# A change to a kernel

A Trainium2 kernel in raw Bass. Each change is traced through the code before it is run; then its result is given, and at the end why.

## The inputs

From the reference program:

~~~python
D_MODEL = 1024
BATCH = 1
SEQ = 512
DEPTH = 1
CHUNK = 64
EPS = 1e-6
D_RNN = 1024
RNN_BLOCKS = 8
RNN_BW = D_RNN // RNN_BLOCKS
CONV_W = 4
RG_C = 8.0
GLA_HEADS = 4
GLA_DK = 128
GLA_DV = 256
GLA_RANK = 16
GLA_TAU = 16.0
N_EXPERTS = 128
TOP_K = 8
D_EXPERT = 256
D_SHARED = 256
ROUTED_SCALE = 2.5
MOE_BLOCK = 64
IN_SPLITS = (D_RNN, D_RNN, GLA_HEADS * GLA_DK, GLA_HEADS * GLA_DK, GLA_HEADS * GLA_DV, GLA_HEADS * GLA_DV, GLA_RANK, D_MODEL, D_MODEL)
N_IN = 2 * D_RNN + 2 * GLA_HEADS * GLA_DK + 2 * GLA_HEADS * GLA_DV + GLA_RANK + 2 * D_MODEL
kernel_name = 'hybrid_rglru_gla_moe_adaln_encoder'
_drawn_inputs = setup_inputs
def setup_inputs(seed: int = 0) -> dict:
    key = jax.random.key(seed)
    ks = jax.random.split(key, 32)
    L, D = DEPTH, D_MODEL
    def nrm(k, shape, scale):
        return jax.random.normal(k, shape, jnp.float32) * scale
    def gain(k, shape):
        return 1.0 + 0.02 * jax.random.normal(k, shape, jnp.float32)
    a_pow = jax.random.uniform(ks[12], (L, D_RNN), jnp.float32, minval=0.9, maxval=0.999)
    a0 = a_pow ** (1.0 / RG_C)
    rg_lambda = jnp.log(a0) - jnp.log1p(-a0)
    return {
        'x': nrm(ks[0], (BATCH, SEQ, D), 1.0),
        'c': nrm(ks[1], (BATCH, D), 1.0),
        'ada_w': nrm(ks[2], (L, D, 6 * D), 0.5 * D ** -0.5),
        'ada_b': nrm(ks[3], (L, 6 * D), 0.02),
        'norm1_g': gain(ks[4], (L, D)),
        'w_in': nrm(ks[5], (L, D, N_IN), D ** -0.5),
        'conv_w': nrm(ks[6], (L, CONV_W, D_RNN), CONV_W ** -0.5),
        'conv_b': nrm(ks[7], (L, D_RNN), 0.02),
        'rg_wa': nrm(ks[8], (L, RNN_BLOCKS, RNN_BW, RNN_BW), RNN_BW ** -0.5),
        'rg_ba': nrm(ks[9], (L, D_RNN), 0.02),
        'rg_wx': nrm(ks[10], (L, RNN_BLOCKS, RNN_BW, RNN_BW), RNN_BW ** -0.5),
        'rg_bx': nrm(ks[11], (L, D_RNN), 0.02),
        'rg_lambda': rg_lambda,
        'gla_w_up': nrm(ks[13], (L, GLA_RANK, GLA_HEADS * GLA_DK), GLA_RANK ** -0.5),
        'gla_b_up': nrm(ks[14], (L, GLA_HEADS * GLA_DK), 0.02),
        'gla_norm_g': gain(ks[15], (L, GLA_HEADS, GLA_DV)),
        'w_branch_a': nrm(ks[16], (L, D_RNN, D), D_RNN ** -0.5),
        'w_branch_b': nrm(ks[17], (L, GLA_HEADS * GLA_DV, D), (GLA_HEADS * GLA_DV) ** -0.5),
        'w_out': nrm(ks[18], (L, D, D), D ** -0.5),
        'norm2_g': gain(ks[19], (L, D)),
        'router_w': nrm(ks[20], (L, D, N_EXPERTS), D ** -0.5),
        'router_b': nrm(ks[21], (L, N_EXPERTS), 0.01),
        'exp_w_gu': nrm(ks[22], (L, N_EXPERTS, D, 2 * D_EXPERT), D ** -0.5),
        'exp_w_down': nrm(ks[23], (L, N_EXPERTS, D_EXPERT, D), D_EXPERT ** -0.5),
        'shared_w_gu': nrm(ks[24], (L, D, 2 * D_SHARED), D ** -0.5),
        'shared_w_down': nrm(ks[25], (L, D_SHARED, D), D_SHARED ** -0.5),
        'final_g': gain(ks[26], (D,)),
    }
def setup_inputs(seed=0):
    import zlib
    import numpy as np
    out = dict(_drawn_inputs(seed))
    spreads = {}
    factors = {'norm1_g': 3.348,
     'rg_ba': 49.061,
     'rg_bx': 37.958,
     'gla_b_up': 7.915,
     'gla_norm_g': 22.325,
     'final_g': 7.63,
     'conv_b': 4.903,
     'norm2_g': 6.638,
     'router_b': 4.176}
    for name, (base, spread) in spreads.items():
        noise = np.random.default_rng([zlib.crc32(name.encode()), seed]).standard_normal(out[name].shape)
        drawn = base * np.exp(spread * noise) if base else spread * noise
        out[name] = __import__('jax').numpy.asarray(drawn.astype(out[name].dtype))
    for name, factor in factors.items():
        out[name] = (out[name] * factor).astype(out[name].dtype)
    return out
~~~

## The kernel

This version passes the check below. Parts that the changes do not touch are left out, as marked.

~~~python
from contextlib import ExitStack
import concourse.bass as bass
from concourse import mybir
ALU = mybir.AluOpType
ACT = mybir.ActivationFunctionType
F32 = mybir.dt.float32
F32R = mybir.dt.float32r
BF16 = mybir.dt.bfloat16
U32 = mybir.dt.uint32
AX_X = mybir.AxisListType.X
P = 128
T = 512
TT = T // P
D = 1024
KT = D // P
NC = 512
CHUNK = 64
NCHUNK = T // CHUNK
HEADS = 4
DK = 128
DV = 256
# ... lines 22 to 24 left out
RG_C = 8.0
EPS = 1e-6
# ... lines 27 to 40 stand in the diff
W_RX, W_RG, W_Q, W_K, W_V, W_OG, W_LR, W_GA, W_GB = 0, 1024, 2048, 2560, 3072, 4096, 5120, 5136, 6160
ADA_AFTER = {("yb", 0): (4, 5), ("ga", 0): (6,), ("ya", 0): (7,), ("ga", 1): (8, 9), ("out", 0): (10, 11)}
PIECES = 4
PK = KT // PIECES
# ... lines 45 to 86 left out
def layer_program(nc, x, c, ada_w, ada_b, norm1_g, w_in, conv_w, conv_b, rg_wa, rg_ba, rg_wx, rg_bx,
# ... lines 88 to 90 left out
    J = {name: n for n, (name, _) in enumerate(jobs)}
    emptied_by = [engine for _, engine in jobs]
    emptied_n = [emptied_by[:n + 1].count(emptied_by[n]) for n in range(len(jobs))]
    with ExitStack() as ctx:
        def sb(name, shape, dt=F32, where=ctx):
            return where.enter_context(nc.sbuf_tensor(name, shape, dt))
        def sem(name):
            return ctx.enter_context(nc.semaphore(name))
        psum = ctx.enter_context(nc.psum_tensor("psum", [P, BANKS, NC], F32))
# ... lines 100 to 106 left out
        iota_row = sb("iota_row", [P, P])
        block_start = sb("block_start", [P, TABLE])
# ... lines 109 to 111 left out
        rstd = sb("rstd", [P, 8])
        mods = sb("mods", [P, 8, NC])
# ... lines 114 to 124 stand in the diff
        scale_w = sb("scale_w", [P, 2, KT, NC], F32, scale_place)
        scale_place.close()
        w_hi = sb("w_hi", [P, SPLITS, PK, NC], F32R, mix)
        w_lo = sb("w_lo", [P, SPLITS, PK, NC], F32R, mix)
# ... lines 129 to 163 left out
        later = sb("later", [P, P], F32, mix)
        in_chunk = sb("in_chunk", [P, 2], F32, mix)
        state = tmp_tok[:, :, :].rearrange("p s (h v) -> p s h v", h=HEADS)
# ... lines 167 to 192 stand in the diff
        sel = sb("sel", [P, TT, E], F32, moe)
        slot = sb("slot", [P, TT, E], F32, moe)
        mask = sb("mask", [P, TT, E], F32, moe)
# ... lines 196 to 215 stand in the diff
        xg_more = router[:].rearrange("p k e -> p (k e)"), mods[:, 0:2].rearrange("p a n -> p (a n)")
# ... lines 217 to 227 stand in the diff
        dve_emptied = sem("dve_emptied")
        act_own = sem("act_own")
# ... lines 230 to 273 left out
        u2_out = [sem(f"u2_out{s}") for s in range(2)]
        fg_in = sem("fg_in")
# ... lines 276 to 284 left out
        rel_ready = sem("rel_ready")
        pick_ready = sem("pick_ready")
        idx_psum = sem("idx_psum")
        idx_ready = sem("idx_ready")
# ... lines 289 to 301 stand in the diff
        hT_ready = sem("hT_ready")
        y_psum = sem("y_psum")
# ... lines 304 to 310 stand in the diff
        w_ready = sem("w_ready")
# ... lines 312 to 314 left out
        slots_in = [[sem(f"slots_in{t}_{g}") for g in range(SUM_GROUPS)] for t in range(TT)]
# ... lines 316 to 318 left out
        def bank(name):
            return psum[:, J[name] % BANKS, :]
        def wait_job(eng, name):
            eng.wait_ge(job_done, J[name] + 1)
        def wait_emptied(eng, name):
            n = J[name]
            eng.wait_ge(act_emptied if emptied_by[n] == "act" else dve_emptied, emptied_n[n])
# ... lines 326 to 331 left out
            def settle(self):
                self.eng.wait_ge(self.s, self.n)
# ... lines 334 to 348 left out
        S = {name: n for n, name in enumerate(split_names)}
# ... lines 350 to 359 left out
        def split_hi(act, name, pieces=range(PIECES)):
# ... lines 361 to 370 left out
        def split_lo(dve, name, pieces=range(PIECES)):
            for p in pieces:
                at = place_of(name, p)
                dve.wait_ge(hi_ready, PIECES * S[name] + p + 1)
                dve.tensor_tensor(w_lo[:, at], raw(p), w_hi[:, at].bitcast(F32), ALU.subtract).then_inc(pieces_done, 1)
        expert_gu = exp_w_gu[0].rearrange("e (p k) f -> e p k f", k=KT)
        expert_dn = exp_w_down[0].rearrange("e (p j) n -> e p j n", j=2)
        slot_rows = [slot_dram[t * TILE_SLOTS:t * TILE_SLOTS + P * TOP_K].rearrange("(p r) d -> p r d", r=TOP_K) for t in range(TT)]
# ... lines 379 to 387 stand in the diff
        IDX = J["table"] % BANKS
        X0, GU, HT, Y0 = [(IDX + n) % BANKS for n in BANK_STEPS]
        moe_bank = lambda n: psum[:, n, :]
        def live_blocks(eng, ask=True):
            live_n = eng.value_load(live_count[0:1, 0:1], min_val=1, max_val=MOE_BLOCKS)
            with eng.Fori(0, SPANS) as span:
                with eng.If(live_n > span * (SPAN * UNROLL)):
                    with eng.Fori(0, SPAN) as group:
                        i = span * SPAN + group
                        for s in range(UNROLL):
                            b = i * UNROLL + s
                            if not ask:
                                yield i, s, b
                                continue
                            with eng.If(live_n > b):
                                yield i, s, b
                    eng.nop()
        block = ctx.enter_context(nc.Block())
        @block.sync
        def _(sp):
# ... lines 408 to 422 left out
            for n, (name, src) in enumerate(chunks):
                for p in range(PIECES):
                    if n:
                        sp.wait_ge(pieces_done, PIECES * (n - 1) + p + 1)
                    else:
# ... lines 428 to 474 stand in the diff
                if t == 3:
# ... lines 476 to 483 left out
        def _(pool):
            count = Own(pool, pool_own)
            def own(ins):
                count(ins)
                count.settle()
# ... lines 489 to 500 left out
            own(pool.affine_select(ident[:], ident[:], [[-1, P]], ALU.not_equal, 1.0, base=0, channel_multiplier=1))
            own(pool.affine_select(later[:], later[:], [[-1, P]], ALU.is_gt, 0.0, base=0, channel_multiplier=1))
            own(pool.affine_select(tri[:], tri[:], [[1, P]], ALU.is_gt, 0.0, base=0, channel_multiplier=-1))
            own(pool.memset(in_chunk[0:CHUNK, 0:1], 1.0))
            own(pool.memset(in_chunk[CHUNK:P, 1:2], 1.0))
            own(pool.iota(iota_row[:], [[1, P]], base=1, channel_multiplier=0, allow_small_or_imprecise_dtypes=True))
            own(pool.iota(block_start[:], [[P, TABLE]], base=0, channel_multiplier=0, allow_small_or_imprecise_dtypes=True))
            own(pool.memset(later[CHUNK:P, 0:CHUNK], 0.0))
            pool.nop().then_inc(consts_ready, 1)
            pool.wait_ge(row_sum, 3)
            pool.memset(wlr_lo.bitcast(F32), 0.0).then_inc(lr_zero, 1)
            wait_job(pool, ("out", 1, TT - 1))
            pool.memset(xg[:], 0.0).then_inc(xg_zero, 1)
            own(pool.iota(tok_cols[:, :, 0:1], [[0, TT], [0, 1]], base=0, channel_multiplier=1, allow_small_or_imprecise_dtypes=True))
            own(pool.iota(tok_cols[:, :, 1:2], [[P, TT], [0, 1]], base=-NO_ROW, channel_multiplier=0, allow_small_or_imprecise_dtypes=True))
            pool.nop().then_inc(xg_zero, 1)
# ... lines 517 to 535 left out
            def step(n):
                if not isinstance(n, int) or n > 0:
                    pool.wait_ge(step_done, n)
                pool.tensor_tensor(step_word[:], ones[0:1, 0:1], ones[0:1, 0:1], ALU.mult).then_inc(step_done, 1)
            def gather(n, s, at):
                pool.wait_ge(idx_ready, n + 1)
                step(at)
                pool.indirect_dma_start(rows_of(s), None, u2_dram, bass.IndirectOffsetOnAxis(row_idx[:, s], 0),
                                        bounds_check=T - 1, oob_is_err=False).then_inc(gathered[s], 16)
# ... lines 545 to 553 stand in the diff
                pool.indirect_dma_start(slot_dram, bass.IndirectOffsetOnAxis(add_idx[:, s % 2], 0), y_rows[:, s % 2], None,
                                        bounds_check=TT * TILE_SLOTS - 1, oob_is_err=False).then_inc(scattered[s % 2], 16)
        @block.scalar
        def _(act):
# ... lines 558 to 757 left out
            keep_turned(2)
# ... lines 759 to 814 stand in the diff
                act.activation(y_rows[:, s % 2], psum[:, Y0:Y0 + 2, :].rearrange("p g n -> p (g n)"), ACT.Copy, scale=row_w[:, s % 2:s % 2 + 1]).then_inc(y_ready, 1)
            for t in range(TT):
                act.wait_ge(h2_res, t + 1)
                act.activation(tmp_tok[:, 0], x_tok[:, t], ACT.Square, accum_out=stat[:, t:t + 1]).then_inc(sums3, 1)
                act.wait_ge(sums3, t + 1)
                act.activation(rstd[:, t:t + 1], stat[:, t:t + 1], ACT.Sqrt, bias=eps[:], scale=1.0 / D).then_inc(roots3, 1)
        @block.vector
        def _(dve):
# ... lines 823 to 1114 left out
            def shared_up(j):
                wait_job(dve, ("sgu", 2 * j + 1))
                wait_emptied(dve, ("sgu", 2 * j))
                tt(shT[:, j], sgate[:, j], bank(("sgu", 2 * j + 1)), ALU.mult).then_inc(dve_emptied, 1)
# ... lines 1119 to 1124 left out
            own.settle()
            ts(w_sum[:], w_sum[:], ROUTED_SCALE, None, ALU.mult).then_inc(w_part, 1)
# ... lines 1127 to 1135 stand in the diff
            dve.tensor_copy(slot[:].rearrange("p t e -> p (t e)"), bank("pos")).then_inc(dve_emptied, 1)
# ... lines 1137 to 1242 stand in the diff
                stt(row_w[:, s % 2:s % 2 + 1], got[:, s, 2:3], got[:, s, 3:4], got[:, s, 4:5], ALU.add, ALU.add).then_inc(w_ready, 1)
                dve.wait_ge(scattered[s % 2], (2 * i + s // 2) * 16 + 16)
                stt(add_idx[:, s % 2], row_idx[:, s], float(TOP_K), got[:, s, 5:6], ALU.mult, ALU.add).then_inc(add_ready, 1)
# ... lines 1246 to 1256 stand in the diff
                own.settle()
                stt(x_tok[:, t], x_tok[:, t], rstd[:, t:t + 1], row_a[:], ALU.mult, ALU.mult).then_inc(out_ready, 1)
            dve.wait_ge(fg_in, 16)
            for t in range(TT):
                rows = slots_of(t)
# ... lines 1262 to 1279 left out
        def _(pe):
# ... lines 1281 to 1439 left out
            def shared_product(t, ks):
                at = (t // 2 + 2 * (t % 2)) * P
                if ks[0] == 0:
# ... lines 1443 to 1450 stand in the diff
                wait_emptied(pe, ("u2T", t, 1))
                for k in range(KT):
                    mm = pe.matmul(bank("router")[:, t * E:(t + 1) * E], u2T[:, k, t * P:(t + 1) * P], router[:, k], start=(k == 0), stop=(k == KT - 1))
# ... lines 1454 to 1471 left out
            for t in range(TT):
                for i in range(t + 1):
                    mm = pe.matmul(bank("pos")[:, t * E:(t + 1) * E], tri[:] if i == t else ones_b[:], mask_b[:, i], start=(i == 0), stop=(i == t))
# ... lines 1475 to 1478 left out
            product("bstart_row", lambda k: nb_rep[:], lambda k: tri[:], dst=bank("bstart_row")[:, 0:E], tiles=1)
            shared_product(0, range(6, KT - 1))
            pe.wait_ge(over_ready, 1)
            product("table", lambda k: ones_b[:, 0:1], lambda k: over[:], dst=bank("table")[0:1, 0:TABLE], tiles=1)
# ... lines 1483 to 1493 stand in the diff
                if not isinstance(n, int) or n:
                    pe.wait_ge(xT_ready, n)
# ... lines 1496 to 1513 stand in the diff
            shared_product(2, range(3))
            find(1)
# ... lines 1516 to 1519 left out
            wait_emptied(pe, "bstart_row")
            turn_rows(0, 0, 16)
            shared_product(3, range(7))
# ... lines 1523 to 1549 stand in the diff
            pe.wait_ge(xT_ready, live_n + 2)
            pe.wait_ge(idx_ready, live_n + AHEAD)
            pe.wait_ge(h_ready, live_n + 1)
            pe.wait_ge(dve_emptied, emptied_by.count("dve"))
# ... lines 1554 to 1572 left out
def kernel(**inputs):
# ... lines 1574 to 1579 left out
    for name in _INS:
        a = _np.ascontiguousarray(inputs[name])
        arrays[f"in_{name}"] = a
        args.append(nc.dram_tensor(f"in_{name}", a.shape, _mybir.dt.from_np(a.dtype), kind="ExternalInput").ap())
# ... lines 1584 to 1587 left out
~~~

## The check

Each version is built for the chip and then run in the instruction-level simulator with its race detector on. The run must end, and the outputs must be finite and agree with the reference within bounds. A version can fail by a data race, a semaphore race, a deadlock, NaN or inf, wrong values, a read of memory that it has not written, or a refusal by the build. The simulator fills memory that was never written with NaN and refuses most reads of bytes that still belong to an earlier tile.

## Change 1, to the kernel above

~~~diff
--- before.py
+++ after.py
@@ -27,14 +27,19 @@
 E = 128
 TOP_K = 8
 DE = 256
-MOE_BLOCKS = (T * TOP_K - E) // P + E
+STREAMS = 2
+W = P // STREAMS
+PARTS = (T * TOP_K - E) // W + E
+MOE_BLOCKS = -(-PARTS // STREAMS)
 UNROLL, SPAN = 4, 4
 SPANS = -(-MOE_BLOCKS // (UNROLL * SPAN))
 AHEAD = 4
+STEPS = SPANS * SPAN * UNROLL + 2 * UNROLL
+STAGES = 3
 BANK_STEPS = 5, 7, 1, 2
 TILE_SLOTS = P * TOP_K + TOP_K
 NO_ROW = 2 * T
-TABLE = SPANS * SPAN * UNROLL + 2 * UNROLL
+TABLE = STREAMS * STEPS
 SUM_GROUPS = 4
 ROUTED_SCALE = 2.5
 BANKS = 8
@@ -114,11 +119,8 @@
         g2_row = mods[:, 6:8, :].rearrange("p a b -> p (a b)")
         row_a = sb("row_a", [P, D])
         tmp_tok = sb("tmp_tok", [P, 2, D])
-        ring_place = ExitStack()
-        ring = sb("ring", [P, 2, KT, NC], F32, ring_place)
-        ring_place.close()
-        gu_hi = sb("gu_hi", [P, 2, KT, 2 * DE], F32R)
         mix = ExitStack()
+        ring = sb("ring", [P, 2, KT, NC], F32, mix)
         uT_hi = sb("uT_hi", [P, KT, T], F32R, mix)
         uT_lo = sb("uT_lo", [P, KT, T], F32R, mix)
         scale_place = ExitStack()
@@ -167,26 +169,23 @@
         CW, CB, BA, BX, LAM, GN, AB, N1, CC = 0, 32, 40, 48, 56, 64, 72, 88, 96
         mix.close()
         moe = ExitStack()
-        lo_place = ExitStack()
-        slots_b = sb("slots_b", [P, TOP_K, D], F32, lo_place)
-        lo_place.close()
-        gu_lo = sb("gu_lo", [P, 2, KT, 2 * DE], F32R, moe)
-        raw_second = slots_b[:, TOP_K // 2:].rearrange("p k (a n) -> p (k a) n", a=2)
-        raw_place = ExitStack()
-        slots_c = sb("slots_c", [P, TOP_K, D], F32, raw_place)
-        raw_place.close()
-        gu_raw = sb("gu_raw", [P, KT, 2 * DE], F32, moe)
-        w_dn = sb("w_dn", [P, 3, 2, D], F32, moe)
+        slots_place = ExitStack()
+        slots = sb("slots", [P, 3, TOP_K, D], F32, slots_place)
+        slots_place.close()
+        stage = sb("stage", [P, STAGES, 6, D], F32, moe)
+        w_now = sb("w_now", [P, STREAMS, 6, D], F32, moe)
+        gu_part = lambda q, k: w_now[:, q, k // 2, (k % 2) * NC:(k % 2 + 1) * NC]
+        dn_part = lambda q, j, g: w_now[:, q, 4 + j, g * NC:(g + 1) * NC]
         u2T = ring[:, 1]
-        sgu_w = w_dn[:, 1:3].rearrange("p o j (a n) -> p (o j a) n", a=2)
-        xT_hi = sb("xT_hi", [P, 2, KT, P], F32R, moe)
-        xT_lo = sb("xT_lo", [P, 2, KT, P], F32R, moe)
+        sgu_w = ring[:, 0]
+        xT = sb("xT", [P, 2, KT, P], F32, moe)
+        square = xT[:, 0].rearrange("p k n -> p (k n)")
+        w_left = xT[:, 1, 0:TT]
         xg = sb("xg", [P, 2, D], F32, moe)
+        sdown_w = xg
         y_rows = tmp_tok
-        w_left = slots_b[:, TOP_K // 2, 0:TT * E].rearrange("p (t e) -> p t e", t=TT)
-        shT = sb("shT", [P, 2, T], F32, moe)
-        sdown_w = sb("sdown_w", [P, 2, D], F32, moe)
-        square = sdown_w[:, 0]
+        shT = mods[:, 4:6]
+        rows = sb("rows", [P, D], F32, moe)
         router = sb("router", [P, KT, E], F32, moe)
         bias_row = sb("bias_row", [P, E], F32, moe)
         scores = sb("scores", [P, TT, E], F32, moe)
@@ -196,20 +195,19 @@
         mask_b = sb("mask_b", [P, TT, E], BF16, moe)
         top8 = sb("top8", [P, TT, TOP_K], F32, moe)
         w3 = sb("w3", [P, 4, TT, E], BF16, moe)
-        n_col = sb("n_col", [P, 8], F32, moe)
+        n_col = sb("n_col", [P, 16], F32, moe)
         nb_rep = sb("nb_rep", [P, P], BF16, moe)
         over = sb("over", [P, TABLE], BF16, moe)
-        expert_of = mods[0:1, 2, 0:TABLE].bitcast(U32)
-        live_of = mods[0:1, 3, 0:TABLE].bitcast(U32)
+        step_expert = mods[0:1, 2, 0:TABLE].bitcast(U32)
+        step_load = mods[0:1, 2, 256:256 + TABLE].bitcast(U32)
+        step_loads = mods[0:1, 3, 0:TABLE].bitcast(U32)
         pick = scores[:, 0:2].bitcast(BF16).rearrange("p a (b n) -> p (a b) n", b=2)
-        pick_cols = sb("pick_cols", [P, TT, 6], BF16, moe)
+        pick_cols = sb("pick_cols", [P, TT, STREAMS, 6], BF16, moe)
         tok_cols = sb("tok_cols", [P, TT, 2], F32, moe)
         w_sum = sb("w_sum", [P, TT], F32, moe)
         got = sb("got", [P, UNROLL, 8], F32, moe)
-        rel = sb("rel", [P, TT, 1], F32, moe)
+        rel = sb("rel", [P, TT, STREAMS], F32, moe)
         row_idx = sb("row_idx", [P, UNROLL, 1], U32, moe)
-        order_of = mods[0:1, 4, 0:TABLE].bitcast(U32)
-        fresh_of = mods[0:1, 5, 0:TABLE].bitcast(U32)
         add_idx = sb("add_idx", [P, 2, 1], U32, moe)
         live_count = sb("live_count", [1, 1], U32, moe)
         row_w = sb("row_w", [P, 2], F32, moe)
@@ -217,11 +215,12 @@
         gate_h = sel[:, 0:2].rearrange("p a n -> p (a n)")
         h_tok = sel[:, 2:4].rearrange("p a n -> p (a n)")
         hT = mask[:, 0:2]
-        live_row = square[0:1, 0:TABLE]
-        expert_row = square[0:1, 256:512]
-        fresh_row = square[0:1, 512:768]
-        sgate = sdown_w[:, 1].rearrange("p (j n) -> p j n", j=2)
-        slots_a = ring[:].rearrange("p r (s a) n -> p (r s) (a n)", a=2)
+        live_row = rows[0:1, 0:TABLE]
+        expert_row = rows[0:1, 256:256 + TABLE]
+        fresh_row = rows[0:1, 512:512 + TABLE]
+        turn_row = rows[0:1, 768:768 + TABLE]
+        by_step = lambda row, q: row[:, 0:TABLE].rearrange("o (n q) -> o q n", q=STREAMS)[:, q]
+        sgate = tmp_tok[:, 0].rearrange("p (j n) -> p j n", j=2)
         moe.close()
         job_done = sem("job_done")
         act_emptied = sem("act_emptied")
@@ -289,13 +288,13 @@
         gathered = [sem(f"gathered{s}") for s in range(UNROLL)]
         xT_psum = sem("xT_psum")
         xT_ready = sem("xT_ready")
-        xT_hi_ready = sem("xT_hi_ready")
-        gu_in = [sem(f"gu_in{p}") for p in range(PIECES)]
-        second_in = [sem(f"second_in{p}") for p in range(PIECES)]
-        gu_hi_ready = sem("gu_hi_ready")
-        gu_split = sem("gu_split")
-        w_loaded = [sem(f"w_loaded{s}") for s in range(UNROLL)]
-        gu_done = sem("gu_done")
+        first_gu = [[sem(f"first_gu{q}_{g}") for g in range(2)] for q in range(STREAMS)]
+        first_dn = [sem(f"first_dn{q}") for q in range(STREAMS)]
+        gu_in = [sem(f"gu_in{g}") for g in range(2)]
+        dn_in = sem("dn_in")
+        gu_moved = [sem(f"gu_moved{g}") for g in range(2)]
+        dn_moved = sem("dn_moved")
+        gu_used = sem("gu_used")
         silu_done = sem("silu_done")
         h_ready = sem("h_ready")
         hT_psum = sem("hT_psum")
@@ -304,7 +303,6 @@
         y_ready = sem("y_ready")
         scattered = [sem(f"scattered{s}") for s in range(2)]
         found = sem("found")
-        sgu_used = sem("sgu_used")
         w_part = sem("w_part")
         w_done = sem("w_done")
         first_ready = sem("first_ready")
@@ -379,9 +377,9 @@
         def rows_of(s):
             return (xg[:, 0], xg[:, 1], *xg_more)[s % UNROLL]
         def slots_of(t):
-            return (slots_a, slots_b, slots_c)[t % 3]
-        def gu_of(w, order, p):
-            return w[:, bass.ds(order % 2, 1), PK * p:PK * p + PK].rearrange("p o k f -> p (o k) f")
+            return slots[:, t % 3]
+        def staged(load, first, n):
+            return stage[:, bass.ds((load + 1) % STAGES, 1), first:first + n].rearrange("p o a n -> p (o a) n")
         x_rows = x[0].rearrange("(t p) d -> p t d", p=P)
         SMALL = 1 + 2 * TT
         VECS = 9
@@ -428,47 +426,46 @@
                         sp.wait_ge(row_sum, 1)
                     sp.dma_start(raw(p), src[:, PK * p:PK * p + PK]).then_inc(piece_in[p], 16)
             sp.wait_ge(pieces_done, PIECES * len(chunks))
-            wait_job(sp, ("out", 1, TT - 1))
             sp.dma_start(sgu_w, k_major(shared_w_gu[0])).then_inc(shared_in[0], 16)
             wait_emptied(sp, ("out", 1, TT - 1))
-            def load_piece(e, p, to=gu_raw, landed=gu_in):
-                sp.dma_start(to[:, PK * p:PK * p + PK], expert_gu[bass.ds(e, 1), :, PK * p:PK * p + PK].rearrange("o p k f -> p (o k) f")).then_inc(landed[p], 16)
+            def gu_half(e, g):
+                return expert_gu[bass.ds(e, 1), :, 4 * g:4 * g + 4].rearrange("o p k f -> p (o k f)")
+            def dn_whole(e):
+                return expert_dn[bass.ds(e, 1)].rearrange("o p j n -> p (o j n)")
             sp.wait_ge(first_ready, 1)
-            first = sp.value_load(expert_of[0:1, 0:1], min_val=0, max_val=E - 1)
-            for p in range(PIECES):
-                load_piece(first, p)
-            sp.dma_start(w_dn[:, 0], expert_dn[bass.ds(first, 1)].rearrange("o p j n -> p (o j) n")).then_inc(w_loaded[0], 16)
+            experts = []
+            for q in range(STREAMS):
+                if q == 1:
+                    sp.wait_ge(first_ready, 2)
+                experts.append(sp.value_load(step_expert[0:1, q:q + 1], min_val=0, max_val=E - 1))
+                for g in range(2):
+                    sp.dma_start(w_now[:, q, 2 * g:2 * g + 2].rearrange("p a n -> p (a n)"), gu_half(experts[q], g)).then_inc(first_gu[q][g], 16)
+            for q in range(STREAMS):
+                sp.dma_start(w_now[:, q, 4:6].rearrange("p a n -> p (a n)"), dn_whole(experts[q])).then_inc(first_dn[q], 16)
+            for g in range(2):
+                sp.nop().then_inc(gu_in[g], 16)
+            sp.nop().then_inc(dn_in, 16)
             sp.wait_ge(tables_ready, 1)
-            def load_gu(b):
-                fresh = sp.value_load(fresh_of[0:1, bass.ds(b, 1)], min_val=0, max_val=1)
-                with sp.If(fresh > 0):
-                    e = sp.value_load(expert_of[0:1, bass.ds(b, 1)], min_val=0, max_val=E - 1)
-                    order = sp.value_load(order_of[0:1, bass.ds(b, 1)], min_val=0, max_val=E)
-                    for p in range(PIECES):
-                        sp.wait_ge(gu_split, order * PIECES + p + 1)
-                        load_piece(e, p)
-            def load_down(b, s):
-                with sp.If(live_n > b):
-                    e = sp.value_load(expert_of[0:1, bass.ds(b, 1)], min_val=0, max_val=E - 1)
-                    fresh = sp.value_load(fresh_of[0:1, bass.ds(b, 1)], min_val=0, max_val=1)
-                    order = sp.value_load(order_of[0:1, bass.ds(b, 1)], min_val=0, max_val=E)
-                    sp.wait_ge(y_psum, b + 1)
-                    sp.dma_start(w_dn[:, bass.ds(order % 3, 1)].rearrange("p o j n -> p (o j) n"), expert_dn[bass.ds(e, 1)].rearrange("o p j n -> p (o j) n"),
-                                 cond=fresh > 0, bounds_check="skip_entire_dma").then_inc(w_loaded[s], 16)
-            fresh = sp.value_load(fresh_of[0:1, 1:2], min_val=0, max_val=1)
-            with sp.If(fresh > 0):
-                second = sp.value_load(expert_of[0:1, 1:2], min_val=0, max_val=E - 1)
-                for p in range(PIECES):
-                    load_piece(second, p, raw_second, second_in)
+            def load(n, q):
+                turn = sp.value_load(step_load[0:1, bass.ds(STREAMS * n + q, 1)], min_val=0, max_val=TABLE)
+                with sp.If(turn > 0):
+                    e = sp.value_load(step_expert[0:1, bass.ds(STREAMS * n + q, 1)], min_val=0, max_val=E - 1)
+                    for g in range(2):
+                        sp.wait_ge(gu_moved[g], turn)
+                        sp.wait_ge(gu_in[g], turn * 16)
+                        sp.dma_start(staged(turn, 2 * g, 2).rearrange("p a n -> p (a n)"), gu_half(e, g)).then_inc(gu_in[g], 16)
+                    sp.wait_ge(dn_moved, turn)
+                    sp.wait_ge(dn_in, turn * 16)
+                    sp.dma_start(staged(turn, 4, 2).rearrange("p a n -> p (a n)"), dn_whole(e)).then_inc(dn_in, 16)
+            for i, s, b in live_blocks(sp, ask=False):
+                for q in range(STREAMS):
+                    load(b + 1, q)
             live_n = sp.value_load(live_count[0:1, 0:1], min_val=1, max_val=MOE_BLOCKS)
-            load_gu(2)
-            wait_job(sp, ("sgu", TT - 1))
-            load_down(1, 1)
-            for i, s, b in live_blocks(sp, ask=False):
-                load_gu(b + 3)
-                load_down(b + 2, (s + 2) % UNROLL)
+            sp.wait_ge(xT_psum, live_n + 2)
+            for s in range(UNROLL):
+                sp.wait_ge(gathered[s], (live_n + AHEAD - 1 - s) // UNROLL * 16 + 16)
+            sp.dma_start(row_a[:], final_g.rearrange("(o d) -> o d", o=1).broadcast_to([P, D])).then_inc(fg_in, 16)
             sp.dma_start(sdown_w[:], shared_w_down[0].rearrange("(j p) n -> p j n", p=P)).then_inc(shared_in[1], 16)
-            live_n = sp.value_load(live_count[0:1, 0:1], min_val=1, max_val=MOE_BLOCKS)
             sp.wait_ge(scattered[0], (live_n + 1) // 2 * 16 + 16)
             sp.wait_ge(scattered[1], live_n // 2 * 16 + 16)
             for t in range(TT):
@@ -545,9 +542,17 @@
             for n in range(AHEAD):
                 gather(n, n, n)
             pool.wait_ge(tables_ready, 1)
+            def move_down(n):
+                pool.wait_ge(y_psum, n + 3)
+                for q in range(STREAMS):
+                    turn = pool.value_load(step_load[0:1, bass.ds(STREAMS * n + q, 1)], min_val=0, max_val=TABLE)
+                    with pool.If(turn > 0):
+                        pool.wait_ge(dn_in, turn * 16 + 16)
+                        pool.tensor_copy(w_now[:, q, 4:6], staged(turn, 4, 2)).then_inc(dn_moved, 1)
             for i, s, b in live_blocks(pool):
                 pool.wait_ge(xT_psum, b + 1)
                 gather(b + AHEAD, s, 2 * b + AHEAD)
+                move_down(b + 1)
                 pool.wait_ge(y_ready, b + 3)
                 pool.wait_ge(add_ready, b + 1)
                 step(2 * b + AHEAD + 1)
@@ -759,56 +764,39 @@
             keep_turned(3)
             wait_job(act, "router")
             act.activation(scores[:].rearrange("p t e -> p (t e)"), bank("router"), ACT.Sigmoid).then_inc(act_emptied, 1)
-            act.dma_start(row_a[:], final_g.rearrange("(o d) -> o d", o=1).broadcast_to([P, D])).then_inc(fg_in, 16)
             def shared_gate(j):
                 wait_job(act, ("sgu", 2 * j))
                 act.activation(sgate[:, j], bank(("sgu", 2 * j)), ACT.Silu).then_inc(act_emptied, 1)
+            act.wait_ge(u2_out[0], 32)
             shared_gate(0)
-            def rows_hi(n, s):
+            def rows_turned(n, s):
                 act.wait_ge(xT_psum, n + 1)
-                act.activation(xT_hi[:, s % 2].rearrange("p k n -> p (k n)"), psum[:, X0:X0 + 2, :].rearrange("p g n -> p (g n)"), ACT.Copy).then_inc(xT_hi_ready, 1)
-            def first_hi(pieces):
-                for p in pieces:
-                    act.wait_ge(gu_in[p], 16)
-                    act.activation(gu_hi[:, 0, PK * p:PK * p + PK], gu_raw[:, PK * p:PK * p + PK], ACT.Copy).then_inc(gu_hi_ready, 1)
-            def second_hi():
-                fresh = act.value_load(fresh_of[0:1, 1:2], min_val=0, max_val=1)
-                with act.If(fresh > 0):
-                    for p in range(PIECES):
-                        if p < PIECES - 1:
-                            act.wait_ge(sgu_used, p + 1)
-                        else:
-                            wait_job(act, ("sgu", TT - 1))
-                        act.wait_ge(second_in[p], 16)
-                        act.nop().then_inc(gu_in[p], 16)
-                        act.activation(gu_hi[:, 1, PK * p:PK * p + PK], raw_second[:, PK * p:PK * p + PK], ACT.Copy).then_inc(gu_hi_ready, 1)
-            def expert_hi(n, pieces):
-                fresh = act.value_load(fresh_of[0:1, bass.ds(n, 1)], min_val=0, max_val=1)
-                with act.If(fresh > 0):
-                    order = act.value_load(order_of[0:1, bass.ds(n, 1)], min_val=0, max_val=E)
-                    for p in pieces:
-                        act.wait_ge(gu_in[p], order * 16 + 16)
-                        act.activation(gu_of(gu_hi, order, p), gu_raw[:, PK * p:PK * p + PK], ACT.Copy).then_inc(gu_hi_ready, 1)
+                act.activation(xT[:, s % 2].rearrange("p k n -> p (k n)"), psum[:, X0:X0 + 2, :].rearrange("p g n -> p (g n)"), ACT.Copy).then_inc(xT_ready, 1)
+            def move_second(n):
+                act.wait_ge(gu_used, 2 * n)
+                for q in range(STREAMS):
+                    turn = act.value_load(step_load[0:1, bass.ds(STREAMS * n + q, 1)], min_val=0, max_val=TABLE)
+                    with act.If(turn > 0):
+                        act.wait_ge(gu_in[1], turn * 16 + 16)
+                        act.activation(w_now[:, q, 2:4], staged(turn, 2, 2), ACT.Copy).then_inc(gu_moved[1], 1)
             def silu(n):
-                act.wait_ge(gu_done, n + 1)
+                act.wait_ge(gu_used, 2 * n + 2)
                 if not isinstance(n, int) or n:
                     act.wait_ge(h_ready, n)
                 act.activation(gate_h, moe_bank(GU)[:, 0:DE], ACT.Silu).then_inc(silu_done, 1)
             act.nop().then_inc(y_ready, 2)
-            first_hi(range(PIECES))
-            rows_hi(0, 0)
+            rows_turned(0, 0)
             shared_gate(1)
+            rows_turned(1, 1)
             act.wait_ge(tables_ready, 1)
-            second_hi()
-            rows_hi(1, 1)
             silu(0)
+            move_second(1)
             for i, s, b in live_blocks(act):
-                rows_hi(b + 2, s)
+                rows_turned(b + 2, s)
                 act.wait_ge(hT_psum, b + 1)
                 act.activation(hT.rearrange("p j n -> p (j n)"), moe_bank(HT)[:, 0:2 * P], ACT.Copy).then_inc(hT_ready, 1)
-                expert_hi(b + 2, range(PIECES - 1))
                 silu(b + 1)
-                expert_hi(b + 2, (PIECES - 1,))
+                move_second(b + 2)
                 act.wait_ge(w_ready, b + 1)
                 act.wait_ge(scattered[s % 2], (2 * i + s // 2) * 16 + 16)
                 act.wait_ge(y_psum, b + 4)
@@ -1127,9 +1115,9 @@
             wait_job(dve, "count")
             dve.tensor_copy(n_col[:, 0:1], bank("count")[:, 0:1]).then_inc(dve_emptied, 1)
             wait_emptied(dve, "count")
-            own(ts(n_col[:, 4:8], block_start[:, 0:TT], n_col[:, 0:1], None, ALU.is_lt))
-            own.settle()
-            own(dve.tensor_reduce(n_col[:, 1:2], n_col[:, 4:8], AX_X, ALU.add))
+            own(ts(n_col[:, 8:16], block_start[:, 0:T // W], n_col[:, 0:1], None, ALU.is_lt))
+            own.settle()
+            own(dve.tensor_reduce(n_col[:, 1:2], n_col[:, 8:16], AX_X, ALU.add))
             own.settle()
             ts(nb_rep[:], ones_b[:], n_col[:, 1:2], None, ALU.mult).then_inc(nb_ready, 1)
             wait_job(dve, "pos")
@@ -1137,106 +1125,97 @@
             wait_job(dve, "bstart_col")
             tt(n_col[:, 3:4], bank("bstart_col")[:, 0:1], n_col[:, 1:2], ALU.add).then_inc(dve_emptied, 1)
             wait_emptied(dve, "bstart_col")
-            own(ts(n_col[:, 3:4], n_col[:, 3:4], float(P), None, ALU.mult))
+            own(ts(n_col[:, 3:4], n_col[:, 3:4], float(W), None, ALU.mult))
             own.settle()
             wait_job(dve, "bstart_row")
-            ts(sel[:, 0], bank("bstart_row")[:, 0:E], float(P), 1.0, ALU.mult, ALU.add).then_inc(dve_emptied, 1)
+            ts(sel[:, 0], bank("bstart_row")[:, 0:E], float(W), 1.0, ALU.mult, ALU.add).then_inc(dve_emptied, 1)
             wait_emptied(dve, "bstart_row")
             ts(over[:], block_start[:], n_col[:, 3:4], None, ALU.is_ge).then_inc(over_ready, 1)
             own(dve.tensor_tensor_scan(w3[:, 3].rearrange("p t e -> p (t e)"), mask_b[:].rearrange("p t e -> p (t e)"),
                                        mask_b[:].rearrange("p t e -> p (t e)"), -1.0, ALU.add, ALU.bypass))
             wait_job(dve, "table")
-            own(ts(expert_row[:, 0:TABLE], bank("table")[0:1, 0:TABLE], float(E - 1), None, ALU.min))
-            own.settle()
-            own(dve.tensor_copy(expert_of, expert_row[:, 0:TABLE]))
+            own(ts(expert_row, bank("table")[0:1, 0:TABLE], float(E - 1), None, ALU.min))
+            ts(live_row, bank("table")[0:1, 0:TABLE], float(E), None, ALU.is_lt).then_inc(dve_emptied, 1)
+            own.settle()
+            wait_emptied(dve, "table")
+            own(dve.tensor_copy(by_step(step_expert, 0), expert_row[:, 0:STEPS]))
+            own(dve.tensor_reduce(n_col[0:1, 2:3], live_row.rearrange("o (n q) -> o q n", q=STREAMS)[:, 0], AX_X, ALU.add))
             own.settle()
             dve.nop().then_inc(first_ready, 1)
-            dve.nop().then_inc(gu_split, PIECES)
+            own(dve.tensor_copy(live_count[:], n_col[0:1, 2:3]))
+            own.settle()
+            steps = dve.value_load(live_count[0:1, 0:1], min_val=1, max_val=MOE_BLOCKS)
+            own(dve.tensor_copy(by_step(step_expert, 1), expert_row[:, bass.ds(steps, STEPS)]))
+            own.settle()
+            dve.nop().then_inc(first_ready, 1)
             own(tt(slot[:], slot[:], sel[:, 0:1].broadcast_to([P, TT, E]), ALU.add))
             own.settle()
             own(tt(slot[:], slot[:], mask_b[:], ALU.mult))
             dve.wait_ge(xg_zero, 2)
-            own(dve.tensor_copy(pick_cols[:, :, 0:2], tok_cols[:]))
+            for q in range(STREAMS):
+                own(dve.tensor_copy(pick_cols[:, :, q, 0:2], tok_cols[:]))
             dve.wait_ge(w_done, 1)
             own.settle()
             def pick_rows(n):
-                e = dve.value_load(expert_of[0:1, bass.ds(n, 1)], min_val=0, max_val=E - 1)
+                chosen = [dve.value_load(step_expert[0:1, bass.ds(STREAMS * n + q, 1)], min_val=0, max_val=E - 1) for q in range(STREAMS)]
                 if not isinstance(n, int) or n:
                     dve.wait_ge(idx_psum, n)
-                ts(rel[:], slot[:, :, bass.ds(e, 1)], block_start[:, bass.ds(n, 1)], None, ALU.subtract).then_inc(rel_ready, 1)
-                dve.tensor_copy(pick_cols[:, :, 2:6], w3[:, :, :, bass.ds(e, 1)].rearrange("p w t o -> p t (w o)")).then_inc(pick_ready, 1)
-                dve.wait_ge(rel_ready, n + 1)
-                tt(pick, iota_row[:].unsqueeze(1).broadcast_to([P, TT, P]), rel[:].broadcast_to([P, TT, P]), ALU.is_equal).then_inc(pick_ready, 1)
+                for q in range(STREAMS):
+                    ts(rel[:, :, q:q + 1], slot[:, :, bass.ds(chosen[q], 1)], block_start[:, bass.ds(steps * q + n, 1)], None, ALU.subtract).then_inc(rel_ready, 1)
+                for q in range(STREAMS):
+                    dve.tensor_copy(pick_cols[:, :, q, 2:6], w3[:, :, :, bass.ds(chosen[q], 1)].rearrange("p w t o -> p t (w o)")).then_inc(pick_ready, 1)
+                dve.wait_ge(rel_ready, STREAMS * n + STREAMS)
+                tt(pick.rearrange("p t (q w) -> p t q w", q=STREAMS), iota_row[:, 0:W].unsqueeze(1).unsqueeze(1).broadcast_to([P, TT, STREAMS, W]),
+                   rel[:].unsqueeze(3).broadcast_to([P, TT, STREAMS, W]), ALU.is_equal).then_inc(pick_ready, 1)
             def find_rows(n, s):
                 dve.wait_ge(idx_psum, n + 1)
                 dve.tensor_copy(got[:, s, 0:6], moe_bank(IDX)[:, 0:6]).then_inc(found, 1)
                 dve.wait_ge(found, n + 1)
                 stt(row_idx[:, s], got[:, s, 0:1], float(NO_ROW), got[:, s, 1:2], ALU.add, ALU.add).then_inc(idx_ready, 1)
-            def rows_lo(n, s):
-                dve.wait_ge(xT_hi_ready, n + 1)
-                tt(xT_lo[:, s % 2].rearrange("p k n -> p (k n)"), psum[:, X0:X0 + 2, :].rearrange("p g n -> p (g n)"),
-                   xT_hi[:, s % 2].rearrange("p k n -> p (k n)").bitcast(F32), ALU.subtract).then_inc(xT_ready, 1)
-            def first_lo(pieces):
-                for p in pieces:
-                    dve.wait_ge(gu_hi_ready, p + 1)
-                    at = slice(PK * p, PK * p + PK)
-                    tt(gu_lo[:, 0, at], gu_raw[:, at], gu_hi[:, 0, at].bitcast(F32), ALU.subtract).then_inc(gu_split, 1)
-            def second_lo(pieces):
-                fresh = dve.value_load(fresh_of[0:1, 1:2], min_val=0, max_val=1)
-                with dve.If(fresh > 0):
-                    for p in pieces:
-                        dve.wait_ge(gu_hi_ready, PIECES + p + 1)
-                        at = slice(PK * p, PK * p + PK)
-                        tt(gu_lo[:, 1, at], raw_second[:, at], gu_hi[:, 1, at].bitcast(F32), ALU.subtract).then_inc(gu_split, 1)
-            def expert_lo(n, pieces):
-                fresh = dve.value_load(fresh_of[0:1, bass.ds(n, 1)], min_val=0, max_val=1)
-                with dve.If(fresh > 0):
-                    order = dve.value_load(order_of[0:1, bass.ds(n, 1)], min_val=0, max_val=E)
-                    for p in pieces:
-                        dve.wait_ge(gu_hi_ready, order * PIECES + p + 1)
-                        tt(gu_of(gu_lo, order, p), gu_raw[:, PK * p:PK * p + PK], gu_of(gu_hi, order, p).bitcast(F32), ALU.subtract).then_inc(gu_split, 1)
+            def move_first(n):
+                dve.wait_ge(gu_used, 2 * n - 1)
+                for q in range(STREAMS):
+                    turn = dve.value_load(step_load[0:1, bass.ds(STREAMS * n + q, 1)], min_val=0, max_val=TABLE)
+                    with dve.If(turn > 0):
+                        dve.wait_ge(gu_in[0], turn * 16 + 16)
+                        dve.tensor_copy(w_now[:, q, 0:2], staged(turn, 0, 2)).then_inc(gu_moved[0], 1)
             def gated_up(n):
                 dve.wait_ge(silu_done, n + 1)
                 if not isinstance(n, int) or n:
                     dve.wait_ge(hT_psum, n)
                 tt(h_tok, gate_h, moe_bank(GU)[:, DE:2 * DE], ALU.mult).then_inc(h_ready, 1)
             def tables():
-                own(ts(live_row, bank("table")[0:1, 0:TABLE], float(E), None, ALU.is_lt))
-                ts(live_of[0:1, :], bank("table")[0:1, 0:TABLE], float(E), None, ALU.is_lt).then_inc(dve_emptied, 1)
+                own(ts(n_col[0:1, 3:4], n_col[0:1, 2:3], float(W), None, ALU.mult))
+                own(tt(fresh_row[:, 1:TABLE], expert_row[:, 1:TABLE], expert_row[:, 0:TABLE - 1], ALU.not_equal))
+                own(dve.memset(fresh_row[:, 0:1], 0.0))
                 own.settle()
-                own(dve.tensor_reduce(n_col[0:1, 2:3], live_row, AX_X, ALU.add))
-                own(dve.memset(fresh_row[:, 0:1], 1.0))
-                own(tt(fresh_row[:, 1:TABLE], expert_row[:, 1:TABLE], expert_row[:, 0:TABLE - 1], ALU.not_equal))
+                own(tt(fresh_row, fresh_row, live_row, ALU.mult))
                 own.settle()
-                own(dve.tensor_copy(live_count[:], n_col[0:1, 2:3]))
-                own(tt(fresh_row[:, 0:TABLE], fresh_row[:, 0:TABLE], live_row, ALU.mult))
+                for q in range(STREAMS):
+                    own(stt(by_step(turn_row, q), block_start[0:1, 0:STEPS], n_col[0:1, 3:4], fresh_row[:, bass.ds(steps * q, STEPS)], ALU.is_lt, ALU.mult))
                 own.settle()
-                own(dve.tensor_copy(fresh_of, fresh_row[:, 0:TABLE]))
-                own(dve.tensor_tensor_scan(live_row, fresh_row[:, 0:TABLE], fresh_row[:, 0:TABLE], -1.0, ALU.add, ALU.bypass))
+                own(dve.memset(turn_row[:, 0:STREAMS], 0.0))
                 own.settle()
-                own(dve.tensor_copy(order_of, live_row))
+                own(dve.tensor_tensor_scan(live_row, turn_row, turn_row, 0.0, ALU.add, ALU.bypass))
                 own.settle()
-                wait_emptied(dve, "table")
+                own(dve.tensor_copy(step_loads, live_row))
+                own(tt(step_load, live_row, turn_row, ALU.mult))
+                own.settle()
                 dve.nop().then_inc(tables_ready, 1)
             pick_rows(0)
             find_rows(0, 0)
+            pick_rows(1)
             tables()
-            pick_rows(1)
             find_rows(1, 1)
             pick_rows(2)
-            first_lo(range(2))
             shared_up(0)
             find_rows(2, 2)
-            first_lo(range(2, PIECES))
-            rows_lo(0, 0)
             pick_rows(3)
-            second_lo(range(2))
             find_rows(3, 3)
-            rows_lo(1, 1)
-            second_lo(range(2, PIECES))
             pick_rows(AHEAD)
+            shared_up(1)
             gated_up(0)
-            shared_up(1)
+            move_first(1)
             for i, s, b in live_blocks(dve):
                 dve.wait_ge(idx_ready, b + 1)
                 dve.wait_ge(y_ready, b + 1)
@@ -1246,11 +1225,9 @@
                 dve.wait_ge(w_ready, b + 1)
                 dve.wait_ge(add_ready, b + 1)
                 find_rows(b + AHEAD, s)
-                rows_lo(b + 2, s)
                 pick_rows(b + AHEAD + 1)
-                expert_lo(b + 2, range(PIECES - 1))
                 gated_up(b + 1)
-                expert_lo(b + 2, (PIECES - 1,))
+                move_first(b + 2)
             def normed(t):
                 dve.wait_ge(roots3, t + 1)
                 own(dve.reciprocal(rstd[:, t:t + 1], rstd[:, t:t + 1]))
@@ -1443,8 +1420,6 @@
                     start_job(("sgu", t))
                 for k in ks:
                     mm = pe.matmul(bank(("sgu", t)), sgu_w[:, k, at:at + P], u2T[:, k], start=(k == 0), stop=(k == KT - 1))
-                    if t == TT - 1 and k % PK == PK - 1 and k < KT - 1:
-                        mm.then_inc(sgu_used, 1)
                 if ks[-1] == KT - 1:
                     end_job(mm)
             def route(t):
@@ -1483,11 +1458,13 @@
             shared_product(0, range(KT - 1, KT))
             shared_product(1, range(6))
             def find(n):
-                pe.wait_ge(pick_ready, 2 * n + 2)
+                pe.wait_ge(pick_ready, (STREAMS + 1) * (n + 1))
                 if not isinstance(n, int) or n:
                     pe.wait_ge(idx_ready, n)
                 for t in range(TT):
-                    mm = pe.matmul(moe_bank(IDX)[:, 0:6], pick[:, t], pick_cols[:, t], start=(t == 0), stop=(t == TT - 1))
+                    for q in range(STREAMS):
+                        at = slice(q * W, q * W + W)
+                        mm = pe.matmul(moe_bank(IDX)[at, 0:6], pick[:, t, at], pick_cols[:, t, q], start=(t == 0), stop=(t == TT - 1))
                 mm.then_inc(idx_psum, 1)
             def turn_rows(n, s, uses):
                 pe.wait_ge(gathered[s], uses)
@@ -1496,18 +1473,19 @@
                 for k in range(KT):
                     mm = pe.transpose(moe_bank(X0 + k // 4)[:, (k % 4) * P:(k % 4 + 1) * P], rows_of(s)[:, bass.ds(k, P, KT)], ident[:])
                 mm.then_inc(xT_psum, 1)
-            def gate_up(n, s, order):
-                pe.wait_ge(xT_hi_ready, n + 1)
-                pe.wait_ge(gu_hi_ready, order * PIECES + PIECES)
-                for m, (w, rows) in enumerate(((gu_hi, xT_hi), (gu_hi, xT_lo), (gu_lo, xT_hi))):
-                    if m == 1:
-                        pe.wait_ge(xT_ready, n + 1)
-                    elif m == 2:
-                        pe.wait_ge(gu_split, order * PIECES + 2 * PIECES)
-                    for k in range(KT):
-                        mm = pe.matmul(moe_bank(GU), rows[:, s % 2, k], w[:, bass.ds(order % 2, 1), k].rearrange("p o n -> p (o n)"),
-                                       start=(k == 0 and m == 0), stop=(k == KT - 1 and m == 2))
-                mm.then_inc(gu_done, 1)
+            def gate_up(n, s, loads):
+                pe.wait_ge(xT_ready, n + 1)
+                for g in range(2):
+                    if loads is None:
+                        for q in range(STREAMS):
+                            pe.wait_ge(first_gu[q][g], 16)
+                    else:
+                        pe.wait_ge(gu_moved[g], loads + STAGES)
+                    for k in range(4 * g, 4 * g + 4):
+                        for q in range(STREAMS):
+                            at = slice(q * W, q * W + W)
+                            mm = pe.matmul(moe_bank(GU)[at, :], xT[:, s % 2, k, at], gu_part(q, k), start=(k == 0), stop=(k == KT - 1))
+                    mm.then_inc(gu_used, 1)
             pe.nop().then_inc(y_psum, 3)
             find(0)
             shared_product(1, range(6, KT))
@@ -1523,27 +1501,33 @@
             turn_rows(1, 1, 16)
             shared_product(3, range(7, KT))
             find(3)
-            gate_up(0, 0, 0)
+            for g in range(2):
+                pe.nop().then_inc(gu_moved[g], STAGES)
+            pe.nop().then_inc(dn_moved, STAGES)
+            gate_up(0, 0, None)
             wait_emptied(pe, ("sgu", 1))
             wait_emptied(pe, ("sgu", 2))
             pe.wait_ge(tables_ready, 1)
+            for q in range(STREAMS):
+                pe.wait_ge(first_dn[q], 16)
             for i, s, b in live_blocks(pe):
-                order = pe.value_load(order_of[0:1, bass.ds(b, 1)], min_val=0, max_val=E)
-                after = pe.value_load(order_of[0:1, bass.ds(b + 1, 1)], min_val=0, max_val=E)
+                loads = pe.value_load(step_loads[0:1, bass.ds(STREAMS * b + STREAMS - 1, 1)], min_val=0, max_val=TABLE)
+                after = pe.value_load(step_loads[0:1, bass.ds(STREAMS * b + 2 * STREAMS - 1, 1)], min_val=0, max_val=TABLE)
                 turn_rows(b + 2, (s + 2) % UNROLL, 16 * (i + (s + 2) // UNROLL) + 16)
-                find(b + AHEAD)
                 pe.wait_ge(h_ready, b + 1)
                 for j in range(2):
                     mm = pe.transpose(moe_bank(HT)[:, j * P:(j + 1) * P], h_tok[:, bass.ds(j, P, 2)], ident[:])
                 mm.then_inc(hT_psum, 1)
+                find(b + AHEAD)
                 gate_up(b + 1, s + 1, after)
                 pe.wait_ge(hT_ready, b + 1)
-                pe.wait_ge(w_loaded[s], 16 * i + 16)
+                pe.wait_ge(dn_moved, loads + STAGES)
                 pe.wait_ge(y_ready, b + 2)
                 for g in range(2):
                     for j in range(2):
-                        mm = pe.matmul(moe_bank(Y0 + g), hT[:, j], w_dn[:, bass.ds(order % 3, 1), j, g * NC:(g + 1) * NC].rearrange("p o n -> p (o n)"),
-                                       start=(j == 0), stop=(j == 1))
+                        for q in range(STREAMS):
+                            at = slice(q * W, q * W + W)
+                            mm = pe.matmul(moe_bank(Y0 + g)[at, :], hT[:, j, at], dn_part(q, j, g), start=(j == 0), stop=(j == 1))
                 mm.then_inc(y_psum, 1)
             live_n = pe.value_load(live_count[0:1, 0:1], min_val=1, max_val=MOE_BLOCKS)
             pe.wait_ge(y_ready, live_n + 2)
~~~

### Trace

1. Hunks in order.
- Constants: STREAMS 2, W 64, PARTS, MOE_BLOCKS, STEPS, STAGES 3, and TABLE = STREAMS * STEPS.
- SBUF: `ring` moves into `mix`; `gu_hi`, `gu_lo`, `gu_raw` and `w_dn` go; `slots`, `stage`, `w_now`, `xT` and `rows` arrive; `sdown_w` is `xg`; `shT` is `mods[:, 4:6]`; `sgate` is `tmp_tok[:, 0]`.
- Tables: `step_expert`, `step_load`, `step_loads`, `by_step`; `pick_cols` and `rel` get a stream axis.
- Semaphores: `first_gu`, `first_dn`, `gu_in[2]`, `dn_in`, `gu_moved`, `dn_moved`, `gu_used`.
- SP: direct first loads, staged later loads, late `final_g` and `sdown_w` loads.
- Pool: `move_down`. ACT: `rows_turned`, `move_second`. DVE: block counts in W, two-stream tables and picks, `move_first`.
- PE: `find`, `gate_up` and the down product in two 64-column halves; `find` after the hT transposes.

2. Sizes. PARTS = (4096 - 128)//64 + 128 = 190, MOE_BLOCKS = 95, SPANS = ceil(95/16) = 6, STEPS = 96 + 8 = 104, TABLE = 208. `expert_row` is 256:464 and `step_load` is 256:464 within 512 columns. `expert_row[:, bass.ds(steps, STEPS)]` ends at most at 95 + 104 = 199. The "table" product writes 208 fp32 columns, inside one bank. These fit.

3. Staging. `turn` starts at 1 for the first later load. Its place is (1 + 1) % 3 = 2, and SP waits `gu_moved` >= 1, met by PE's nop of 3. Turn 4 uses place 2 again and waits `gu_moved` >= 4, which is load 1 moved. `gu_in[g]` stands at 16 after the nop; load 1 brings 32, and the mover waits 1*16 + 16 = 32. Each load waits for the earlier total, so one DMA is in flight per semaphore and partial increments cannot be mistaken. This closes on `sp.wait_ge(gu_in[g], turn * 16)`.

4. Overwrites of `w_now`. `move_first(n)` waits `gu_used` >= 2n - 1: for n = 1 that is the first half of `gate_up(0)`. `move_second(n)` waits 2n. `move_down(n)` waits `y_psum` >= n + 3, the end of step n - 1 given the initial 3. PE then waits `gu_moved[g]` >= after + 3. SP, Pool, ACT and DVE read `step_load` and PE reads `step_loads`, both made from the same scan, so counts agree whatever its contents, provided the scan is monotone, and a scan of 0/1 values is.

5. PSUM halves. `moe_bank(GU)[at, :]` starts at partition 0 or 64, with stationary `xT[:, s % 2, k, at]` of 64 columns. Each stream has its own `start` at k = 0. The Trainium skill's PSUM page states that the clearing covers only written quadrants; 0-63 and 64-127 share none. The same holds for IDX and Y0. Does starting q = 1 clear q = 0's sum? No, by that rule.

6. Now the units of `block_start`. Its only printed writer is untouched: `pool.iota(block_start[:], [[P, TABLE]], base=0, ...)`, so column j holds 128*j. Its readers now work in W = 64. Does anything rescale it? `ts(n_col[:, 8:16], block_start[:, 0:T // W], n_col[:, 0:1], None, ALU.is_lt)` compares 0, 128, ..., 896 with the expert's count. A count of 32 gives 1, but a count of 70 also gives 1, where 64-row parts need 2. No printed line rescales.

7. The table. `n_col[:, 3:4]` becomes end_e * 64 through `float(W)`, and `over` is `block_start >= n_col[:, 3:4]`, that is 128*j >= 64*end_e. With 4096 picks over 128 experts the average count is 32; take the case where every expert has nb = 1 and end_e = e + 1. Then table[j] counts experts with e + 1 <= 2j, giving 2j: j = 0 gives expert 0, j = 1 gives expert 2, j = 2 gives expert 4. Odd experts never appear.

8. Live count. In this case table[j] < 128 holds for j < 64. `live_row.rearrange(...)[:, 0]` sums the even j, 32, so `steps` = 32. Stream 0 walks parts 0..31 (experts 0..62 even) and stream 1 parts 32..63 (64..126 even). For part j, `slot` starts at 64*2j + 1 and `block_start[j]` is 128j, so `rel` is 1.. and even experts do find their rows. Odd experts' rows are never picked.

9. Weights. In `tables`, `n_col[0:1, 3:4]` = 32*64 = 2048, and `block_start[0:1, 0:STEPS]` is below it only for n < 16. So `turn_row` is zero for n = 16..31 even though experts change, and those steps multiply with the weights of step 15. A second wrong result, with no missing signal: a zero turn skips load and move alike, and PE's `loads` stays put. No hang arises from this.

10. Consequence in DRAM. Scatter writes `slot_dram` row by `add_idx`, one row per token and rank, through an `indirect_dma_start` on which no accumulate is printed. With complete coverage every one of the 8 rows of a token is written. In this case a token's rows for odd experts are never written, about half of 4096, plus rows beyond 64 of a crowded expert. Unselected picks give `got` = 0, so `row_idx` is NO_ROW = 1024 and out of bounds; they write nothing useful into the missing rows.

11. The end of the kernel loads tiles through `slot_rows[t]`, that is all P * TOP_K rows, into `slots_of(t)`, and they are summed into `x_tok`. Is `slot_dram` zeroed beforehand? No printed line does so; some Pool lines (517 to 535) are left out and nothing is claimed for them. With never-written memory filled with NaN, the missing rows hold NaN when these loads read them.

12. Remaining places. `sdown_w` over `xg` waits `xT_psum` >= live_n + 2 and the last gathers of each slot. `slots` overlays `stage` and `w_now`; the slot loads wait both `scattered` totals, which follow the last y product. `sgate` over `tmp_tok` waits `u2_out[0]`. `find` waits `pick_ready` >= 3(n + 1), matching two copies and one compare per step. `rel_ready` >= 2n + 2 matches two subtractions. None of these outranks step 7.

13. Weighing. The stale 128 stride of `block_start` against W = 64 is certain on every schedule and skips experts. Counts stay consistent, so the run should end. The unwritten `slot_dram` rows are the first visible effect, as NaN; if an unseen line fills that buffer, the result would be finite but wrong, and a strict reader might call it an unwritten read. The forecast is NaN.

Verdict before the run: it produces NaN or inf (chance of passing: 4 in 100).

### Result

The version failed with a data race.

~~~text
RaceCondition: Single-core race (core 0)
WRITE(stage) without proper synchronization with prior op READ(ring) which is PE instruction #2313, but this WRITE is only synchronized with PE instructions through #2312. The current op is SDMA packets on HWDGE queue of SP (qSPDynamicHW) engines 0,1,2,3,4,5,6,7,8,9,10,11,12,13,14,15 (#143 on engine 0).
Prior Instruction I-7825 :  PE Matmult wait:S[dve_emptied]>=70 out=[dt.float32@psum_set+2560:[[4096, 128], [1, 512]]] in=[dt.float32@ring_set+4096:[[8192, 128], [1, 512]], dt.float32@ring_set+384:[[8192, 128], [1, 128]]] start_tensor_calc=True stop_tensor_calc=False tile_size=(128, 128) tile_position=(0, 0) 
Current Instruction I-516 :  SP DMACopy out=[dt.float32@stage_set:R[SP_tmp_510][[18432, 128], [1, 2048]], R64[SP_bcreg0_lo:SP_bcreg0_hi]] in=[dt.float32@in_exp_w_gu_set:R[SP_tmp_514][[4096, 128], [1, 2048]], R64[SP_bcreg0_lo:SP_bcreg0_hi]] queue=qSPDynamicHW mode=Copy oob_is_err=True cce_op=AluOpType.bypass single_packet=False ant_dge_precooked=True  update:S[gu_in0]+=16
~~~

## Trying a fix

PE's #2313 is the k = 0 product of `shared_product(3, range(7))`: it reads `ring` at 4096 (`u2T`) and 384 (`sgu_w`). SP's I-516, updating `gu_in0`, writes `stage`. Moving `ring` into `mix` put it, 32 KiB, under stage places 0 and 1 (24 KiB each). Load 1 takes place 2; load 2 takes place 0, and its wait `gu_moved[0]` >= 2 is met by PE's `nop`, which does not signal completion of earlier matmuls. `turn_rows(1, 1, 16)` likely supplies the ordering through #2312, by waiting on `xT_ready`. A repair must order SP after the last shared product; one wait before all staged loads also covers the down halves and place 1. Separately, steps 6 to 9 hold: `block_start` must step by W, or the hidden wrong values follow.

~~~diff
--- before.py
+++ after.py
@@ -447,4 +447,5 @@
             sp.nop().then_inc(dn_in, 16)
             sp.wait_ge(tables_ready, 1)
+            wait_job(sp, ("sgu", TT - 1))
             def load(n, q):
                 turn = sp.value_load(step_load[0:1, bass.ds(STREAMS * n + q, 1)], min_val=0, max_val=TABLE)
@@ -502,5 +503,5 @@
             own(pool.memset(in_chunk[CHUNK:P, 1:2], 1.0))
             own(pool.iota(iota_row[:], [[1, P]], base=1, channel_multiplier=0, allow_small_or_imprecise_dtypes=True))
-            own(pool.iota(block_start[:], [[P, TABLE]], base=0, channel_multiplier=0, allow_small_or_imprecise_dtypes=True))
+            own(pool.iota(block_start[:], [[W, TABLE]], base=0, channel_multiplier=0, allow_small_or_imprecise_dtypes=True))
             own(pool.memset(later[CHUNK:P, 0:CHUNK], 0.0))
             pool.nop().then_inc(consts_ready, 1)
~~~

`job_done` rises on the last matmul of `("sgu", 3)`, so every earlier PE read of `ring` precedes any staged write. PE reaches that job without a staged load, so the wait closes no cycle. With the 64 stride, part counts, `over`, `rel` and the `turn_row` limit share one unit, and no tile grows. The remaining risk is a later race at the end of the step loop or in a left-out use of a moved tile. A pass is more likely than not. Chance of passing: 75 in 100.

The patched version passed the check.

The run bears out the staged race and lets the outputs agree with the `block_start` stride in W, though neither hunk was run alone; the patched version was not run on a chip. `wait_job(sp, ("sgu", TT - 1))` cures the race but orders more than needed: load 1 goes to place 2, clear of `ring`. Only loads 2 and 3 need the wait.

## Why change 1 failed

The Trainium skill's PSUM page decides this: an increment on a nop does not signal that earlier matmuls are complete; one on the matmul does. On a chip the nop may fire with the matmul in flight and the DMA may overwrite its operands. Before change 1, `wait_job(sp, ("sgu", TT - 1))` stood before `load_down(1, 1)`, and `sgu_used` guarded `gu_hi` over `u2T`. For the second fault, a table of row starts has to step by the part height.

The trace in hindsight. Step 3 accepted "SP waits `gu_moved` >= 1, met by PE's nop of 3" and asked only about slot reuse, taking the nop as permission to write. Step 1 recorded that `ring` moves into `mix`, yet no step asked which readers of `sgu_w` and `u2T` are still running when `stage` takes the bytes. The removed `wait_job(sp, ("sgu", TT - 1))` was printed, and step 12 never listed it.

Steps 6 to 9 found a real second fault, and the patched version steps `block_start` by W. The first run stopped before showing its effect, so the NaN of steps 11 and 13 was never seen. Step 11 rested on `slot_dram` being unfilled while admitting that Pool lines were unseen. Step 13 called the unwritten rows "the first visible effect", which the race message contradicts, and step 12 closed with "None of these outranks step 7"; both missed the race, which comes at the second staged load.

To carry over. When a change lays a DMA destination over a tile that earlier matmuls read, map each rotating slot to bytes and find a wait that follows the completion of the last reading matmul: on an increment carried by that matmul, by a later PE matmul or by a later PE drain, directly or through another engine. An increment on a PE nop placed after it does not count by itself; it counts only where PE has waited for such a completion, or has drained, before the nop.
